# Two-layer modulated trunk with retention, gated convolution, feed-forward and final norm

A Trainium2 kernel in Tile, and a series of changes to it. Each change is traced through the code, then its result is given.

The kernel carries 256 tokens of width 2048 through a retention layer and a gated convolution layer, each followed by a gated feed-forward, with norms and gates modulated by a conditioning vector. Weights lie in DRAM in order of use as chunks of 128 by 2048; `fetch` loads a chunk into a `raw` slot and `prepare` splits it on the Scalar and Vector engines into high and low parts. `take` hands out one block per product, pops a spent piece from `ready` and prepares pieces ahead, while `order` asserts that the blocks come in sequence. Matmuls are issued in code order into eight PSUM banks, and modulation loads share the `raw` slots with the weight chunks. In the last feed-forward some row pairs use seven products in place of eight, with sums of tokens and differences of weights made beforehand.

## The inputs

The reference program's inputs, by name, type and shape:

~~~text
x: float32 [1, 256, 2048]
c: float32 [1, 2048]
positions: int32 [1, 256]
w_mod: float32 [2, 2048, 12288]
b_mod: float32 [2, 12288]
norm1_g: float32 [2, 2048]
norm2_g: float32 [2, 2048]
ret_w_in: float32 [1, 2048, 12288]
ret_w_out: float32 [1, 4096, 2048]
conv_w_in: float32 [1, 2048, 6144]
conv_w: float32 [1, 3, 2048]
conv_w_out: float32 [1, 2048, 2048]
gla_w_in: float32 [0, 2048, 6160]
gla_w_gate_up: float32 [0, 16, 1024]
gla_b_gate: float32 [0, 1024]
gla_w_out: float32 [0, 2048, 2048]
pool_w: float32 [0, 4, 512, 512]
pool_scale: float32 [0, 2048]
ffn_w_in: float32 [2, 2048, 11264]
ffn_w_out: float32 [2, 5632, 2048]
final_g: float32 [2048]
~~~

## The kernel

This version passes the check below. Parts that the changes do not touch are left out, as marked.

~~~python
import math
from contextlib import ExitStack
import numpy as np
import concourse.bass as bass
import concourse.tile as tile
from concourse import mybir
from concourse._compat import with_exitstack
F32 = mybir.dt.float32
F32R = mybir.dt.float32r
I32 = mybir.dt.int32
AF = mybir.ActivationFunctionType
ALU = mybir.AluOpType
PSUM = bass.MemoryType.PSUM
P = 128
D = 2048
S = 256
KT = D // P
DEPTH = 2
EPS = 1e-6
HEADS = 8
DK = 256
DV = 512
DFF = 5632
FT = DFF // P
CONV_W = 3
ROPE_BASE = 10000.0
CHUNK = 2048
HALF = 1024
SPANS = (((0, 1), (0, 2)), ((2, 3), (0, 6)), ((0, 1), (2, 10)), ((2, 3), (6, 12)), ((4,), (0, 16)))
HEAD_ORDER = (4, 0, 2, 1, 5, 3, 6, 7)
ROW_STEPS = (1.4, 2.0)
START_RAWS = 4
LEAD = 6
ROOTS_AT, SPREAD_AT = 1, 3
TAIL_ROWS = 6
IN_SEVEN, OUT_SEVEN, TURNS_AT, BESIDE_CB, BESIDE_SUMS = (3, 4, 6), ((2, 4, 6), (2, 4, 6)), 2, 40, 48
LAST_TILES = 20, 24
STORE_AT, LOAD_AT = 0, 2
LEAD_RET, LEAD_CONV, LEAD_FFN = 6, 4, 2
AHEAD = 2
MOD_LEAD = 64
MOST = 0.045
MOD_PRIO = -300
STEPS = (8, 8, 20)
RAW_BUFS = 4
PLACES = 5
LEFT, ENDS, EARLIER = 8, 2, 120
Q0, K0, V0, G0 = 0, HEADS * DK, 2 * HEADS * DK, 2 * HEADS * DK + HEADS * DV
SH1, SC1, GT1, SH2, SC2, GT2 = range(6)
class Group:
    def __init__(self, cols, width=P, ks=range(KT)):
        self.items = [c if isinstance(c, tuple) else (c, width) for c in cols]
        self.cols, self.ks = [c for c, _ in self.items], list(ks)
        self.n = sum(w for _, w in self.items) // P
    def blocks(self):
        return [(k, c, w) for k in self.ks for c, w in self.items]
    def uses(self):
        return [(self, k, c, w) for k in self.ks for c, w in self.items]
def ret_in_groups():
    qkg, v = [], []
    for h in range(HEADS):
        q = [Q0 + h * DK + i * P for i in range(2)]
        k = [K0 + h * DK + i * P for i in range(2)]
        qkg.append([q, k, [(G0 + h * DV, DV)]])
        v.append(Group([V0 + h * DV], DV))
    done = [0] * HEADS
    spans = []
    for heads, (a, b) in SPANS:
        assert all(done[h] == a for h in heads)
        for h in heads:
            done[h] = b
        spans.append(Group([c for h in heads for part in qkg[h] for c in part], ks=range(a, b)))
    rest = [[Group(c, ks=range(done[h], KT)) for c in qkg[h]] for h in range(HEADS)]
    return spans, list(zip(rest, v))
def led(cols):
    return [Group(cols[:LEAD])] + [Group([c]) for c in cols[LEAD:]]
def out_groups(parts, tail, lead):
    cols = [c * P for c in range(KT)]
    out = []
    for ks in parts:
        led = cols[:lead]
        out.append([Group(led, ks=ks[:-tail])] + [Group([c], ks=ks[-tail:]) for c in led])
        out[-1] += [Group([c], ks=ks) for c in cols[lead:]]
    return out
def halves(rows):
    n = rows // P // 2
    return [range(n), range(n, 2 * n)]
def head_rows():
    n = DV // P
    ks = [n * h + i for h in HEAD_ORDER for i in range(n)]
    return [ks[: len(ks) // 2], ks[len(ks) // 2 :]]
def conv_in_groups():
    return led([part * D + j * P for j in range(KT) for part in range(3)])
def ffn_in_groups():
    n = FT // 2
    cols = [[part * DFF + j * P for j in range(s * n, (s + 1) * n) for part in range(2)] for s in range(2)]
    return [led(cols[0]), [Group([c]) for c in cols[1]]]
RET_SPANS, RET_HEADS = ret_in_groups()
FIRST_KS = SPANS[0][1][1]
RET_OUT = out_groups(head_rows(), DV // P, LEAD_RET)
CONV_IN = conv_in_groups()
CONV_OUT = out_groups([range(KT)], 1, LEAD_CONV)[0]
FFN_IN = ffn_in_groups()
FFN_OUT = out_groups(halves(DFF), 2, LEAD_FFN)
class Seven:
    n = 2 * DV // P
    def __init__(self, cols, ks):
        self.cols, self.ks = cols, list(ks)
    def blocks(self):
        (a, b), (i, j) = self.cols, self.ks
        return [(i, a, DV), (i, b, DV), (j, b, DV), (j, a, DV)]
    def uses(self):
        return [(self, None, n, DV) for n in ("B22", "B21", "T1", "T3", "B11", "T2", "T4")]
def in_pairs(cols, rows, sevens):
    return [Seven(cols, r) if i in sevens else Group(cols, DV, ks=r) for i, r in rows]
def last_in():
    n, rows = LAST_TILES[0], [(i, [2 * i, 2 * i + 1]) for i in range(KT // 2)]
    cols = [part * DFF + j * P for j in range(n - 4, n) for part in range(2)]
    firsts = [Group(cols[:LEAD])] + [Group([c]) for c in cols[LEAD:]]
    fours = [[*range(0, n - 4, 4)], [*range(n, FT, 4)]]
    return firsts, [[in_pairs([j * P, DFF + j * P], rows, IN_SEVEN) for j in js] for js in fours]
def last_out(part):
    first, n = part * LAST_TILES[0], LAST_TILES[part]
    order = list(range(n // 2))
    if not part:
        a, b = order[-2:]
        order = order[:5] + [a, order[6], b, order[5], order[7]]
    rows = [(i, [first + 2 * i, first + 2 * i + 1]) for i in order]
    out = []
    for c in range(0, D, 2 * DV):
        cols, rest = [c, c + DV], 0
        if part and c + 2 * DV == D:
            rest = TAIL_ROWS // 2
        out.append(in_pairs(cols, rows[: len(rows) - rest], OUT_SEVEN[part]))
        if rest:
            out[-1] += [Group([col], DV, ks=[k for _, r in rows[-rest:] for k in r]) for col in cols]
    return out
LAST_FIRSTS, LAST_IN = last_in()
LAST_OUT = [last_out(part) for part in range(2)]
def in_use_order():
    for g in RET_SPANS:
        yield "ret_w_in", 0, g
    for n, h in enumerate(HEAD_ORDER):
        qkg, v = RET_HEADS[h]
        for g in qkg[:2] + [v] + qkg[2:]:
# ... lines 146 to 149 left out
    for layer in range(DEPTH):
# ... lines 151 to 155 left out
        for part in range(2):
            ins, outs = FFN_IN[part], FFN_OUT[part]
            if layer == DEPTH - 1:
                ins, outs = sum(LAST_IN[part], [] if part else LAST_FIRSTS), sum(LAST_OUT[part], [])
            for g in ins:
                yield "ffn_w_in", layer, g
            for g in outs:
                yield "ffn_w_out", layer, g
def laid_out(arrays):
    total = sum(g.n * P * len(g.ks) for _, _, g in in_use_order())
    out = np.empty((total // CHUNK, P, CHUNK), np.float32)
    at = 0
    for key, i, g in in_use_order():
        assert not isinstance(g, Seven) or at % CHUNK == 0
        for k, c, w in g.blocks():
            o = at % CHUNK
            out[at // CHUNK, :, o : o + w] = arrays[key][i, k * P : (k + 1) * P, c : c + w]
            at += w
    assert at == total and total % CHUNK == 0
    return out
def columns(v):
    return np.ascontiguousarray(v.reshape(-1, P).T)
def table():
    inv = ROPE_BASE ** -np.linspace(0.0, 1.0, DK // 2)
    gamma = 1.0 - 2.0 ** (-5.0 - np.arange(HEADS))
    lag = np.arange(S)[None, :] - np.arange(P)[:, None]
    decay = np.where(lag >= 0, gamma[:, None, None] ** np.maximum(lag, 0), 0.0) * DK**-0.5
    parts = [inv[:, None], np.eye(P), decay.transpose(1, 0, 2).reshape(P, HEADS * S)]
    return np.ascontiguousarray(np.concatenate(parts, axis=1).astype(np.float32))
@with_exitstack
def trunk(ctx: ExitStack, tc: tile.TileContext, x_in, c_in, pos_in, w_mod, cols_in, gain_in, tab_in, w_all, out):
    nc = tc.nc
    const = ctx.enter_context(tc.tile_pool(name="const", bufs=1))
    work = ctx.enter_context(tc.tile_pool(name="work", bufs=2))
    wpool = ctx.enter_context(tc.tile_pool(name="wpool", bufs=1))
    ps = ctx.enter_context(tc.tile_pool(name="ps", bufs=8, space=PSUM))
    serial = [0]
    def name(s):
        serial[0] += 1
        return f"{s}_{serial[0]}"
    def tmp(tag, shape=(P, S), dtype=F32, pool=work, bufs=None):
        return pool.tile(list(shape), dtype, tag=tag, name=name(tag), bufs=bufs)
    ctx.enter_context(tc.manual_schedule(engines={mybir.EngineType.PE}))
    ones = const.tile([P, P], F32, tag="ones", name="ones")
    nc.vector.memset(ones, 1.0)
    cb = const.tile([P, D], F32, tag="cb", name="cb")
    const.tile([P, BESIDE_CB], F32, tag="beside_cb", name="beside_cb")
    x4 = [const.tile([P, 4, S], F32, tag=f"x{i}", name=f"x{i}") for i in range(0, KT, 4)]
    x = [t[:, j, :] for t in x4 for j in range(4)]
    n_cols = cols_in.shape[1]
    cols = const.tile([P, n_cols], F32, tag="cols", name="cols")
    at = [0]
    def taken(n):
        at[0] += n
        return cols[:, at[0] - n : at[0]]
# ... lines 211 to 214 left out
    tab = const.tile([P, 1 + P], F32, tag="tab", name="tab")
    inv_freq, ident = tab[:, 0:1], tab[:, 1 : 1 + P]
    half = const.tile([P, 2], F32, tag="half", name="half")
    nc.vector.memset(half, -0.5)
    flat = [v.rearrange("p a b -> p (a b)") for v in x4]
    differences = flat[2]
    mod_a = [[const.tile([P, KT], F32, tag=f"a{l}{i}", name=f"a{l}{i}") for i in range(2)] for l in range(DEPTH)]
    mod_s = [[const.tile([P, KT], F32, tag=f"s{l}{i}", name=f"s{l}{i}") for i in range(2)] for l in range(DEPTH)]
    mod_g = [[const.tile([P, KT], F32, tag=f"g{l}{i}", name=f"g{l}{i}") for i in range(2)] for l in range(DEPTH)]
    def mod_raw(t, pool=wpool, bufs=RAW_BUFS):
        raw = pool.tile([P, CHUNK], F32, tag="raw", name=name("raw"), bufs=bufs)
        nc.sync.dma_start(raw, w_mod[t])
        return raw
    def modulation(layer, which, j):
        t = layer * 6 * KT + which * KT + j
        raw = mod_raw(t)
        total = tmp("msum", (P, 1), bufs=4)
        with tc.high_priority(offset=MOD_PRIO):
# ... lines 233 to 244 left out
    for layer in range(DEPTH):
        order = [GT1, SC2, SH2, GT2] if layer == 0 else [SC1, SH1, GT1, SC2, SH2, GT2]
        todo += [(layer, which, j) for which in order for j in range(KT)]
    n_mod = len(todo)
    todo.reverse()
    first = RET_SPANS[0].n * FIRST_KS
    early = sum(g.n * len(g.ks) for g in RET_SPANS)
    plan_mod = [(early, 0), (1024, 18), (1984, 49), (5184, n_mod)]
    units, allowed = [0], [0.0]
    def paced(n):
        units[0] += n
        due = 0
        for (a, i), (b, j) in zip(plan_mod, plan_mod[1:]):
            if units[0] >= a:
                due = min(j, i + (units[0] - a) * (j - i) // (b - a))
        allowed[0] = min(allowed[0] + n * MOST, 2.0) if n <= 64 else 0.0
        while todo and n_mod - len(todo) < due and allowed[0] >= 1.0:
            allowed[0] -= 1.0
            modulation(*todo.pop())
    def needed(layer, which, last=KT - 1):
        while any(m[:2] == (layer, which) and m[2] <= last for m in todo):
            modulation(*todo.pop())
    groups = [g for _, _, g in in_use_order()]
    order = [use for g in groups for use in g.uses()]
    order.reverse()
    ready, place, raws, fetched, n_fetched = [], [None], [], [], [0]
    in_seven, n = set(), 0
    for g in groups:
        if isinstance(g, Seven):
            in_seven.add(n // CHUNK)
        n += g.n * P * len(g.ks)
    pieces = [(i, p) for i in range(w_all.shape[0]) for p in ((2, 3, 4, 5) if i in in_seven else (0, 1))]
    def fetch():
        raw = wpool.tile([P, CHUNK], F32, tag="raw", name=name("raw"), bufs=RAW_BUFS)
        nc.sync.dma_start(raw, w_all[n_fetched[0]])
        n_fetched[0] += 1
        fetched.append(raw)
    def prepare(between=None):
        if prepared[0] == len(pieces):
            return
        _, piece = pieces[prepared[0]]
        prepared[0] += 1
        if piece in (0, 2):
            if not fetched:
                fetch()
            raws[:] = [fetched.pop(0)]
            while first <= units[0] < early and len(fetched) < RAW_BUFS - 1 and n_fetched[0] < w_all.shape[0]:
                fetch()
        whole = raws[0]
        b = [whole[:, i : i + DV] for i in range(0, CHUNK, DV)]
        raw = whole[:, :HALF] if piece in (0, 4) else whole[:, HALF:]
        if piece == 2:
            nc.vector.tensor_tensor(differences, whole[:, DV : 3 * DV], whole[:, : 2 * DV], op=ALU.subtract)
        elif piece == 3:
            raw = differences
        elif piece == 4:
            nc.vector.tensor_tensor(b[1], b[2], differences[:, :DV], op=ALU.subtract)
        elif piece == 5:
            nc.vector.tensor_tensor(b[3], b[3], b[1], op=ALU.subtract)
            raw = b[3]
        width, at = raw.shape[1], HALF * (taken_places[0] % PLACES)
        taken_places[0] += 1
        hi, lo = [t[:, at : at + width] for t in split_weights]
        nc.scalar.copy(hi, raw)
        if between:
            between()
        nc.vector.tensor_tensor(lo, raw, hi.bitcast(F32), op=ALU.subtract)
        ready.append((hi, lo, width))
    taken_places = [0]
    split_weights = [
        wpool.tile([P, PLACES * HALF], F32R, tag=tag, name=tag) for tag in ("hi", "lo")
    ]
    prepared = [0]
    def fits():
        return prepared[0] < len(pieces) and len(ready) + 1 <= PLACES
    def take(group, k, col, width=P):
        assert order.pop() == (group, k, col, width)
        i = place[0] or 0
        if i == 0:
            if place[0] == 0:
                ready.pop(0)
            while len(ready) < 1 + AHEAD * (units[0] >= first) or units[0] >= early and fits():
                n = len(ready)
                prepare()
                if len(ready) == n:
                    break
        place[0] = (i + width) % ready[0][2]
        return [t[:, i : i + width] for t in ready[0][:2]]
    def bank():
        return ps.tile([P, 2, S], F32, tag="bank", name=name("bank"))
    asides, since = [], [0]
    def ticked(n):
        since[0] += n
        if asides and since[0] >= asides[0][0]:
            asides.pop(0)[1]()
            since[0] = 0
    def product(g, act, base=0, before=None, banks=None, last=True):
        fresh = not banks
        banks = banks or [bank() for _ in g.cols]
        for k in g.ks:
            if before:
                before(k)
            h = act[k - base]
            for c, pt in zip(g.cols, banks):
                hi, lo = take(g, k, c)
                nc.tensor.matmul(
                    pt, hi, h, start=fresh and k == g.ks[0], stop=False, skip_group_check=True
                )
                nc.tensor.matmul(
                    pt[:, 1, :], lo, h[:, 0, :], start=False, stop=last and k == g.ks[-1], skip_group_check=True
                )
            ticked(len(g.cols))
        paced(len(g.cols) * len(g.ks))
        return banks
    def thrice(o, x, w, first, last):
        (hi, lo), (w_hi, w_lo) = x, w
        nc.tensor.matmul(o, hi, w_hi, start=first, stop=False)
        nc.tensor.matmul(o, hi, w_lo, start=False, stop=False)
        nc.tensor.matmul(o, lo, w_hi, start=False, stop=last)
    def half_of(h, t):
        return [h[:, i, t * P : (t + 1) * P] for i in range(2)]
    def by_token(banks, hi, lo, h, first, last, halves=range(2)):
        for t in halves:
            thrice(banks[t], half_of(h, t), (hi, lo), first, last)
    def packed(g, act, base=0, before=None, between=None, banks=None):
        banks = banks or [bank() for _ in range((g.n + 1) // 2)]
# ... lines 371 to 393 left out
    def summed(pt, dst=None, at=slice(0, S)):
        low = tmp("low", bufs=2)
        nc.scalar.copy(low[:, at], pt[:, 1, at])
        dst = tmp("sum", bufs=4) if dst is None else dst
        nc.vector.tensor_tensor(dst, pt[:, 0, at], low[:, at], op=ALU.add)
        return dst
    def split(dst, src, at=slice(None)):
        nc.scalar.copy(dst[:, 0, at], src)
        nc.vector.tensor_tensor(dst[:, 1, at], src, dst[:, 0, at].bitcast(F32), op=ALU.subtract)
    def squares(acc, t, tag="acc"):
        if acc is None:
            acc = tmp(tag, bufs=1)
            nc.scalar.activation(acc, t, AF.Square)
        else:
            sq = tmp("sq", bufs=2)
            nc.scalar.activation(sq, t, AF.Square)
            nc.vector.tensor_tensor(acc, acc, sq, op=ALU.add)
        return acc
# ... lines 412 to 422 left out
    def norm_roots(pt, n):
        return roots_of(pt[:, 0, 0:2], n)
    def roots_of(total, n):
        r = tmp("rs", (P, 2), bufs=4)
        nc.vector.tensor_scalar(r, total, 1.0 / n, EPS, op0=ALU.mult, op1=ALU.add)
        r2 = tmp("rs", (P, 2), bufs=4)
        nc.gpsimd.tensor_tensor(r2, r, half, op=ALU.pow)
        return r2
    def norm_spread(r):
        pb = bank()
        for t in range(2):
            nc.tensor.matmul(
                pb[:, 0, t * P : (t + 1) * P], r[:, t : t + 1].to_broadcast([P, P]), ident, start=True, stop=True
            )
        return pb[:, 0, :]
    def rstd(accs, n):
        return norm_spread(norm_roots(norm_sums(accs), n))
    def scaled(j, rb, layer, norm):
        u = tmp("u", bufs=3)
        nc.vector.scalar_tensor_tensor(
            u, x[j], mod_a[layer][norm][:, j : j + 1], rb, op0=ALU.mult, op1=ALU.mult
        )
        return u
    def shifted(h, u, j, layer, norm):
        shift = mod_s[layer][norm][:, j : j + 1]
        nc.scalar.activation(h[:, 0, :], u, AF.Identity, bias=shift)
        nc.vector.scalar_tensor_tensor(
            h[:, 1, :], u, shift, h[:, 0, :].bitcast(F32), op0=ALU.add, op1=ALU.subtract
        )
    def modulated(h, j, rb, layer, norm):
        shifted(h, scaled(j, rb, layer, norm), j, layer, norm)
    hpool = ctx.enter_context(tc.tile_pool(name="hpool", bufs=1))
    hpool.tile([P, LEFT], F32, tag="aside", name="aside")
    h_all = hpool.tile([P, (KT + 1) * (ENDS + 2 * S)], F32R, tag="h", name="h")
    hpool.tile([P, 88], F32, tag="beside", name="beside")
    def rows_at(o):
        return [
            h_all[:, o + 2 * S * j : o + 2 * S * (j + 1)].rearrange("p (a b) -> p a b", a=2) for j in range(KT)
        ]
    h = rows_at(EARLIER)
    raw_all = h_all.rearrange("p (k n) -> p k n", k=KT + 1)[:, :KT, :]
    def scaled_only(layer, norm, j):
        needed(layer, SC2 if norm else SC1, j)
        a = mod_a[layer][norm][:, j : j + 1]
        high, low = raw_all[:, j, ENDS : ENDS + S], raw_all[:, j, ENDS + S :]
        nc.scalar.activation(high, x[j], AF.Identity, scale=a)
        nc.vector.scalar_tensor_tensor(low, x[j], a, high.bitcast(F32), op0=ALU.mult, op1=ALU.subtract)
    def normed(accs, layer, norm, g):
# ... lines 471 to 477 left out
        def more(n):
            while made[0] < n:
                modulated(h[made[0]], made[0], root, layer, norm)
                made[0] += 1
# ... lines 482 to 507 left out
        return [lambda dst=None, pt=pt: total(pt, dst) for pt in banks]
    def output(groups, act, which, last, after=None, base=None):
        layer, gate = which[0], mod_g[which[0]][which[1] == GT2]
        first, *groups = groups
# ... lines 512 to 531 left out
    with ExitStack() as inner:
        rm = inner.enter_context(tc.tile_pool(name="rmid", bufs=1))
        def angles():
            both = rm.tile([P, 2, S], I32, tag="mid17", name=name("angles"))
# ... lines 536 to 548 left out
            def angle():
                nc.vector.tensor_copy(ang, pos)
                nc.vector.tensor_scalar(ang, ang, inv_freq, None, op0=ALU.mult)
            def turns(turn):
                nc.vector.tensor_scalar(k, ang, 1.0 / two_pi, turn, op0=ALU.mult, op1=ALU.add)
                nc.vector.tensor_scalar(k, k, magic, None, op0=ALU.add)
                nc.vector.tensor_scalar(k, k, -magic, None, op0=ALU.add)
            def rest_of(dst, shift):
                r = ang
                for part in parts:
                    nc.vector.scalar_tensor_tensor(dst, k, -part, r, op0=ALU.mult, op1=ALU.add)
                    r = dst
                if shift:
                    nc.vector.tensor_scalar(r, r, shift, None, op0=ALU.add)
                nc.vector.tensor_scalar(r, r, 3.1415925, -3.1415925, op0=ALU.min, op1=ALU.max)
            def functions():
                for dst in (sin, cos):
                    nc.scalar.activation(dst, dst, AF.Sin)
# ... lines 567 to 570 left out
        sin = rm.tile([P, S], F32, tag="sin", name="sin")
        cos = rm.tile([P, S], F32, tag="cos", name="cos")
        ahead = {}
        free, tag_of = [f"mid{n}" for n in range(20)], {}
        def rm_tile(key, dtype=F32):
            tag_of[key] = free.pop(0)
            return rm.tile([P, 2, S], dtype, tag=tag_of[key], name=name("rm"))
        def held(key, pt):
            if key in ahead:
                nc.vector.tensor_tensor(ahead[key], ahead[key], pt, op=ALU.add)
            else:
                ahead[key] = rm_tile(key)
                nc.scalar.copy(ahead[key], pt)
        with tc.tile_pool(name="start", bufs=1) as sp:
            raws_of, totals = {}, {}
            def loaded(which, k):
                if k < KT:
                    raws_of[which, k] = mod_raw(which * KT + k, sp, START_RAWS)
            def reduced(which, k):
                if k < KT:
                    raw = raws_of.pop((which, k))
                    total = totals[which, k] = tmp("msum", (P, 1), bufs=4)
                    nc.vector.scalar_tensor_tensor(raw, raw, 1.0, cb, op0=ALU.mult, op1=ALU.mult, accum_out=total)
            def column(which, k):
                dst = (mod_a if which == SC1 else mod_s)[0][0][:, k : k + 1]
                if which == SC1:
                    scale, bias = gain[0][0][:, k : k + 1], gain_1[:, k : k + 1]
                else:
                    scale, bias = 1.0, b_mod[:, which * KT + k : which * KT + k + 1]
                nc.scalar.activation(dst, totals.pop((which, k)), AF.Identity, bias=bias, scale=scale)
                return dst
            normed_x = {}
            def norm_two(i):
                t = normed_x[i] = rm.tile([P, 2, S], F32, tag=f"mid{18 + i % 2}", name=name("two"))
                both = x4[i // 2][:, 2 * (i % 2) : 2 * (i % 2) + 2, :]
                nc.vector.tensor_tensor(t, both, rb.unsqueeze(1).to_broadcast([P, 2, S]), op=ALU.mult)
            def row(k):
                a, b = (column(SC1, k), column(SH1, k)) if k else first_cols
                t = normed_x[k // 2][:, k % 2, :]
# ... lines 610 to 618 left out
            def both_reduced(k):
                reduced(SC1, k + 1)
                after_scale(k)
                ahead_of(k + 2)
            def after_scale(k):
                reduced(SH1, k + 1)
                if k % 2 == 0 and k + 2 < KT:
                    norm_two(k // 2 + 1)
            def ahead_of(k):
                loaded(SC1, k)
                loaded(SH1, k)
                if k < FIRST_KS + 2:
                    fetch()
            with tc.manual_schedule(engines={mybir.EngineType.DVE, mybir.EngineType.Activation}):
                c_row = sp.tile([1, D], F32, tag="raw", name=name("raw"), bufs=START_RAWS)
# ... lines 634 to 643 left out
                eps = const.tile([P, 1], F32, tag="eps", name="eps")
# ... lines 645 to 651 left out
                def silu(i):
                    nc.scalar.activation(cb[:, 2 * S * i : 2 * S * i + 2 * S], spread_c[i], AF.Silu)
                def square(i):
                    sq = [rm.tile([P, 2, S], F32, tag=f"mid{2 * i + n}", name=name("sq")) for n in range(2)]
                    for n in range(2):
                        nc.scalar.activation(sq[n], x4[i][:, 2 * n : 2 * n + 2, :], AF.Square)
                    return sq
                def added(a, b):
                    for n in range(2):
                        nc.vector.tensor_tensor(a[n], a[n], b[n], op=ALU.add)
# ... lines 662 to 670 left out
                gain_1 = const.tile([P, KT], F32, tag="gain1", name="gain1")
# ... lines 672 to 685 left out
                def before(k):
                    low = []
                    prepare(lambda: low.append(row(k)))
                    low[0]()
# ... lines 690 to 704 left out
            def more(n):
                while due and step[0] >= due[0][0]:
                    due.pop(0)[1]()
                step[0] += n / (2.0 * HEADS)
            def span(g):
                n = g.n // 2
                return packed(
                    g, h, before=lambda k: more(n), between=lambda k: more(n), banks=[bank() for _ in range(n)]
                )
# ... lines 714 to 727 left out
        rp = inner.enter_context(tc.tile_pool(name="rpool", bufs=1))
        def rope(s, tag, ours):
# ... lines 730 to 735 left out
            dst = rp.tile([P, 2, 2, S], F32R, tag=tag, name=name(tag))
# ... lines 737 to 739 left out
        def gate(s):
            g = rp.tile([P, 2, S], F32, tag="sg", name=name("sg"), bufs=2)
            nc.scalar.activation(g, s, AF.Silu)
            return g.rearrange("p a b -> p (a b)")
        def values(head, g):
            pts = packed(g, h)
            v = rp.tile([P, 2, 2, DV], F32R, tag="v", name=name("v"))
            for t, pt in enumerate(pts):
                o = pt.rearrange("p a b -> p (a b)")
                nc.scalar.copy(v[:, t, 0, :], o)
                nc.vector.tensor_tensor(v[:, t, 1, :], o, v[:, t, 0, :].bitcast(F32), op=ALU.subtract)
            return v
        def scores(head, q, k):
            decay = rp.tile([P, S], F32, tag="decay", name=name("decay"), bufs=1)
            nc.sync.dma_start(decay, tab_in[:, 1 + P + head * S : 1 + P + (head + 1) * S])
            both = []
            for jt in range(2):
# ... lines 757 to 770 left out
                sp = rp.tile([P, 2, n], F32R, tag=f"sp{jt}", name=name("sp"))
# ... lines 772 to 774 left out
        def mixed(head, both, v, sg):
            total = tmp("osum", (P, 2), bufs=2)
            pts, os = [], []
            def outputs(t):
# ... lines 779 to 786 left out
                sq = rp.tile([P, DV], F32, tag="o", name=name("sq"), bufs=2)
                nc.scalar.activation(sq, pt, AF.Square, accum_out=total[:, t : t + 1])
            def normed_outputs():
                r = roots_of(total, DV)
                for t, pt in enumerate(pts):
                    o = rp.tile([P, DV], F32, tag="o", name=name("o"), bufs=2)
                    nc.vector.scalar_tensor_tensor(o, pt, r[:, t : t + 1], sg[t], op0=ALU.mult, op1=ALU.mult)
                    os.append(o)
            def last_outputs():
                outputs(1)
                normed_outputs()
# ... lines 798 to 823 left out
        def projections(head):
            q = rope(*pair(head, 0), "q", (head, 0) in ahead)
            k = rope(*pair(head, 1), "k", (head, 1) in ahead)
            v = values(head, RET_HEADS[head][1])
            sp = scores(head, q, k)
            sg = [gate(s) for s in pair(head, 2)]
            asides.extend(mixed(head, sp, v, sg))
            since[0] = 0
        def ret_out(part, last):
            after = (lambda j: scaled_only(0, 1, j)) if last else None
            acc = output(RET_OUT[part], mid, (0, GT1), last, after, base=0)
            assert not asides
            for n in range(len(mid)):
                if ("mid", n) in tag_of:
                    free.append(tag_of.pop(("mid", n)))
            return acc
# ... lines 840 to 846 left out
    mpool = mixing.enter_context(tc.tile_pool(name="mpool", bufs=1))
    def sums(g):
        (pt,) = product(g, h)
        return lambda dst=None: summed(pt, dst)
    def silu_times(a, b, g1, m):
        s = a()
        nc.scalar.activation(g1, s, AF.Silu)
        s = b()
        nc.vector.tensor_tensor(m, s, g1, op=ALU.mult)
    for part, groups in enumerate(FFN_IN):
        mid = [mpool.tile([P, 2, S], F32R, tag=f"mid{i}", name=name("mid")) for i in range(FT // 2)]
# ... lines 858 to 867 left out
    mid = [mpool.tile([P, 2, S], F32R, tag=f"mid{i}", name=name("mid")) for i in range(KT)]
    pending, done = [], 0
    for i, g in enumerate(CONV_IN):
        pending += [sums(g)] if i else normed(acc, 1, 0, g)
        while len(pending) >= 3:
            pb, pc, pu = pending[:3]
            pending = pending[3:]
            j = done
            b, c, u = pb(tmp("bsum", pool=mpool, bufs=2)), pc(), pu()
            cu = tmp("cu", (P, CONV_W - 1 + S), pool=mpool, bufs=2)
            nc.vector.memset(cu[:, : CONV_W - 1], 0.0)
            nc.vector.tensor_tensor(cu[:, CONV_W - 1 :], c, u, op=ALU.mult)
            y = tmp("y", pool=mpool, bufs=2)
            nc.vector.tensor_scalar(y, cu[:, 0:S], conv_w[0][:, j : j + 1], None, op0=ALU.mult)
            for i in range(1, CONV_W):
# ... lines 883 to 890 left out
    mpool = ctx.enter_context(tc.tile_pool(name="last", bufs=1))
    dram = ctx.enter_context(tc.tile_pool(name="dram", bufs=1, space=bass.MemoryType.DRAM))
    mpool.tile([P, 120], F32, tag="apart", name="apart")
    h = rows_at(EARLIER)
    def mids(n):
        return [mpool.tile([P, 2, 2, S], F32R, tag=f"mid{i}", name=name("mid")) for i in range(n // 2)]
    first_mid = mids(max(LAST_TILES))[: LAST_TILES[0] // 2]
    xt = [mpool.tile([P, D], F32, tag=f"xt{t}", name=f"xt{t}") for t in range(2)]
    def at(v, c):
        return v[:, c * DV : (c + 1) * DV]
    def turn(t, c):
        pt = bank().rearrange("p a b -> p (a b)")
        for j in range(4):
            nc.tensor.transpose(pt[:, j * P : (j + 1) * P], x[4 * c + j][:, t * P : (t + 1) * P], ident)
        nc.scalar.copy(at(xt[t], c), pt)
    needed(1, GT2)
    in_cb = const.tile([P, D], F32R, tag="cb", name="in_cb")
    tokens_sums = [
        [v.rearrange("p (i n) -> p i n", i=2)] for v in (in_cb[:, : 6 * P], in_cb[:, 6 * P : 12 * P])
    ] + [[mpool.tile([P, 2, 3 * P], F32R, tag="sums_of_tokens", name="sums_of_tokens")]]
    single_sums = [in_cb[:, n * P : (n + 2) * P].rearrange("p (i n) -> p i n", i=2) for n in (12, 14)]
    def tokens_sums_of(a11, a21, a12, a22, third, others):
        u = tmp("u512", (P, DV), pool=mpool, bufs=3)
        s1, s2, s4, s3 = [u[:, n * P : (n + 1) * P] for n in range(4)]
        nc.vector.tensor_tensor(s3, a11, a21, op=ALU.subtract)
        nc.vector.tensor_tensor(s1, a21, a22, op=ALU.add)
        nc.vector.tensor_tensor(s2, s1, a11, op=ALU.subtract)
        nc.vector.tensor_tensor(s4, a12, s2, op=ALU.subtract)
        split(third, s3)
        n = 3 * P // len(others)
        for i, dst in enumerate(others):
            split(dst, u[:, i * n : (i + 1) * n])
    def parts(both):
        return [both[:, i, t * P : (t + 1) * P] for i in range(2) for t in range(2)]
    in_sums = {}
    def made_in_sums():
        tmp("beside_sums", (P, BESIDE_SUMS), bufs=1)
        for tag, n in (("u", 3), ("low", 2), ("sum", 4)):
            single_sums.extend(tmp(tag, (P, 2, P), F32R, bufs=n) for _ in range(n))
        for i in IN_SEVEN:
            both = tmp("u512", (P, 2, S), pool=mpool, bufs=3)
            for n in range(2):
                k = 2 * i + n
                high, low = [h[k].bitcast(F32)[:, v, :] for v in range(2)]
                nc.vector.tensor_tensor(both[:, n, :], high, low, op=ALU.add)
            in_sums[i] = [single_sums.pop() for _ in range(3)]
            tokens_sums_of(*parts(both), h[2 * i][:, :, P:], in_sums[i])
    def three(v):
        return [v[0][:, :, n * P : (n + 1) * P] for n in range(3)] if len(v) == 1 else v
    turns = [lambda t=t, c=c: turn(t, c) for c in range(4) for t in range(2)]
    gate_of = [at(flat[c // 2], c % 2) for c in range(4)]
    gain_of = []
    gate_row = dram.tile([KT, P], F32, tag="gate_row", name="gate_row")
    def gate_stored():
        needed(1, GT2)
        pt = bank()
        nc.tensor.transpose(pt[:KT, 0, :P], mod_g[1][1], ident)
        row = tmp("row", (KT, P), pool=mpool, bufs=1)
        nc.scalar.copy(row, pt[:KT, 0, :P])
        nc.sync.dma_start(gate_row, row)
    def spread():
        whole = gate_row.rearrange("a b -> (a b)").unsqueeze(0)
        for i in range(2):
            o = slice(i * D // 2, (i + 1) * D // 2)
            nc.sync.dma_start(flat[i], whole[:, o].broadcast_to([P, D // 2]))
    total = mpool.tile([P, 2, 4], F32, tag="total", name="total")
    sums_of = mpool.tile([P, 2], F32, tag="sums", name="sums")
    def flat_bank():
        return bank().rearrange("p a b -> p (a b)")
    def gated(t, c, v, priority):
        xs = at(xt[t], c)
        with tc.high_priority(offset=priority):
            nc.vector.tensor_tensor(v, v, gate_of[c], op=ALU.mult)
            nc.vector.tensor_tensor(xs, xs, v, op=ALU.add)
    def added(t, c, pt, last):
        u, xs = tmp("u512", (P, DV), pool=mpool, bufs=3), at(xt[t], c)
        nc.vector.tensor_tensor(u, pt, gate_of[c], op=ALU.mult)
        nc.vector.tensor_tensor(xs, xs, u, op=ALU.add)
# ... lines 969 to 973 left out
        if c == 2:
            some = sums_of[:, t : t + 1]
            nc.gpsimd.tensor_tensor(some, total[:, t, 0:1], total[:, t, 1:2], op=ALU.add)
            nc.gpsimd.tensor_tensor(some, some, total[:, t, 2:3], op=ALU.add)
            nc.gpsimd.tensor_scalar(some, some, 1.0 / D, EPS, op0=ALU.mult, op1=ALU.add)
    def sevens(g, act, base, sums, ours, banks, first, last):
        s1, s2, s4 = [[v[:, n, :] for n in range(2)] for v in sums]
        (a11, s3), (a12, a22) = [[half_of(act[k - base], t) for t in range(2)] for k in g.ks]
        p1, p5, p6, p7 = [(b, first, last) for b in banks]
        for use, x, (o, a, z) in zip(g.uses(), (s4, a12, s1, s3, a11, s2, a22), (
            (ours[0, 1], False, False), (ours[0, 0], False, False), p5, p7, p1, p6, (ours[1, 0], False, False)
        )):
            thrice(o, x, take(*use), a, z)
            if use[2] in ("B21", "T3", "T2"):
                paced(4)
        paced(4)
    def mixed_sums(banks):
        p1, p5, p6, p7 = banks
        u1, u3 = at(flat[3], 0), at(flat[3], 1)
        u2, u4 = [tmp("u512", (P, DV), pool=mpool, bufs=3) for _ in range(2)]
        nc.scalar.copy(u1, p1)
        nc.vector.tensor_tensor(u2, p6, u1, op=ALU.add)
        nc.vector.tensor_tensor(u3, p7, u2, op=ALU.add)
        nc.vector.tensor_tensor(u4, p5, u3, op=ALU.add)
        nc.vector.tensor_tensor(u2, p5, u2, op=ALU.add)
        return {(0, 0): u1, (1, 0): u3, (1, 1): u4, (0, 1): u2}
    def stored(t):
# ... lines 1001 to 1006 left out
        for i in range(2):
# ... lines 1008 to 1011 left out
            else:
                nc.vector.tensor_scalar(b, b, root, None, op0=ALU.mult)
            o = slice(2 * DV * i, 2 * DV * (i + 1))
            nc.sync.dma_start(out[t, :, o], xt[t][:, o])
    waiting = []
    def gathered(groups, act, base, sums, beside=None, mixed=None):
        ours = {(t, j): flat_bank() for t in range(2) for j in range(2)}
        banks, n = [], len(sums)
        for i, g in enumerate(groups):
            if beside:
                beside(i)
            if i == TURNS_AT and waiting:
                waiting.pop(0)()
            if isinstance(g, Seven):
                n -= 1
                banks = banks or [flat_bank() for _ in range(4)]
                of = sums[(g.ks[0] - base) // 2]
                sevens(g, act, base, of, ours, banks, n == len(sums) - 1, n == 0)
                if not n:
                    extra = mixed_sums(banks)
                    if mixed:
                        mixed(extra)
                continue
            if len(g.cols) == 1:
                tail = TAIL_ROWS if g is groups[-1] else 0
                late, j = [], g.cols[0] // DV % 2
                for k in g.ks:
                    weights = take(g, k, *g.items[0])
                    rows = (act[k - base], False, k == g.ks[-1])
                    if tail:
                        late.append((*weights, *rows))
                    else:
                        by_token([ours[t, j] for t in range(2)], *weights, *rows)
                    paced(g.n)
                for t in range(2):
                    for args in late:
                        by_token([ours[t, j] for t in range(2)], *args, halves=[t])
                    added(t, g.cols[0] // DV, ours[t, j], True)
                    if tail:
                        stored(t)
                continue
            for k in g.ks:
                for j, item in enumerate(g.items):
                    ends = i == 0 and k == g.ks[0], g is groups[-1] and k == g.ks[-1]
                    by_token([ours[t, j] for t in range(2)], *take(g, k, *item), act[k - base], *ends)
                paced(g.n)
        return ours, extra
    def last_input(groups, pairs, seven):
        ours, extra = gathered(groups, h, 0, in_sums)
        for (t, j), pt in ours.items():
            nc.vector.tensor_tensor(extra[t, j], pt, extra[t, j], op=ALU.add)
        ms = []
        for t in range(2):
            m = extra[t, 0]
            nc.scalar.activation(m, m, AF.Silu)
            nc.vector.tensor_tensor(m, m, extra[t, 1], op=ALU.mult)
            ms.append(m)
        def turned():
            for n, (dst, of) in enumerate(zip(pairs, seven)):
                pt = bank()
                for i in range(2):
                    for t, m in enumerate(ms):
                        c = slice((2 * n + i) * P, (2 * n + i + 1) * P)
                        nc.tensor.transpose(pt[:, i, t * P : (t + 1) * P], m[:, c], ident)
                if of is not None:
                    both = tmp("u512", (P, 2, S), pool=mpool, bufs=3)
                    nc.scalar.copy(both, pt)
                nc.scalar.copy(dst[:, :, 0, :], pt)
                nc.vector.tensor_tensor(dst[:, :, 1, :], pt, dst[:, :, 0, :].bitcast(F32), op=ALU.subtract)
                if of is not None:
                    tokens_sums_of(*parts(both), dst[:, 0, :, P:], of)
        waiting.append(turned)
    def last_output(part, c, groups, act, base):
        final = part and c
        def beside(i):
            if not part and not c and i == STORE_AT:
                gate_stored()
            if not part and not c and i == LOAD_AT:
                spread()
            if part and not c and i == LOAD_AT:
                last_gain = hpool.tile([P, D], F32, tag="h", name="last_gain")
                nc.sync.dma_start(last_gain, gain_in.broadcast_to([P, D]))
                gain_of.extend(at(last_gain, v) for v in range(4))
        def mixed(extra):
            for (t, j), v in extra.items():
                gated(t, c + j, v, 0)
        sums = {i: three(v) for i, v in zip(OUT_SEVEN[part], tokens_sums)}
        ours, extra = gathered(groups, act, base, sums, beside, mixed if final else None)
        if final:
            return
# ... lines 1102 to 1136 left out
def kernel(**inputs):
# ... lines 1138 to 1155 left out
    aps = {
        k: nc.dram_tensor(k, v.shape, mybir.dt.from_np(v.dtype), kind="ExternalInput").ap() for k, v in arrays.items()
    }
    out = nc.dram_tensor("out", (2, P, D), F32, kind="ExternalOutput").ap()
# ... lines 1160 to 1169 left out
~~~

## The check

Each version is built for the chip and then run in the instruction-level simulator with its race detector on. The run must end, and the outputs must be finite and agree with the reference within bounds. A version can fail by a data race (a PSUM bank conflict among them), a semaphore race, a deadlock, NaN or inf, wrong values, a read of memory that it has not written, or a refusal by the build. The simulator fills memory that was never written with NaN and refuses most reads of bytes that still belong to an earlier tile. Tile gives a tile its slot at its first write; tiles of one tag take their slots in the order in which the code first writes them, while other ready work may be reordered; a deadlock over slots is found when the kernel is built.

## Change 1, to the kernel above

~~~diff
--- before.py
+++ after.py
@@ -42,8 +42,8 @@
 MOST = 0.045
 MOD_PRIO = -300
 STEPS = (8, 8, 20)
-RAW_BUFS = 4
-PLACES = 5
+RAW_BUFS = 3
+PART_BUFS = 3
 LEFT, ENDS, EARLIER = 8, 2, 120
 Q0, K0, V0, G0 = 0, HEADS * DK, 2 * HEADS * DK, 2 * HEADS * DK + HEADS * DV
 SH1, SC1, GT1, SH2, SC2, GT2 = range(6)
@@ -110,7 +110,7 @@
         (a, b), (i, j) = self.cols, self.ks
         return [(i, a, DV), (i, b, DV), (j, b, DV), (j, a, DV)]
     def uses(self):
-        return [(self, None, n, DV) for n in ("B22", "B21", "T1", "T3", "B11", "T2", "T4")]
+        return [(self, None, n, DV) for n in ("B11", "T2", "B22", "B21", "T1", "T3", "T4")]
 def in_pairs(cols, rows, sevens):
     return [Seven(cols, r) if i in sevens else Group(cols, DV, ks=r) for i, r in rows]
 def last_in():
@@ -187,7 +187,7 @@
     nc = tc.nc
     const = ctx.enter_context(tc.tile_pool(name="const", bufs=1))
     work = ctx.enter_context(tc.tile_pool(name="work", bufs=2))
-    wpool = ctx.enter_context(tc.tile_pool(name="wpool", bufs=1))
+    wpool = ctx.enter_context(tc.tile_pool(name="wpool", bufs=PART_BUFS))
     ps = ctx.enter_context(tc.tile_pool(name="ps", bufs=8, space=PSUM))
     serial = [0]
     def name(s):
@@ -273,7 +273,11 @@
         if isinstance(g, Seven):
             in_seven.add(n // CHUNK)
         n += g.n * P * len(g.ks)
-    pieces = [(i, p) for i in range(w_all.shape[0]) for p in ((2, 3, 4, 5) if i in in_seven else (0, 1))]
+    halved = early * P // CHUNK
+    pieces = [
+        (i, p) for i in range(w_all.shape[0])
+        for p in ((2, 3, 4) if i in in_seven else (0, 1) if i < halved else (5,))
+    ]
     def fetch():
         raw = wpool.tile([P, CHUNK], F32, tag="raw", name=name("raw"), bufs=RAW_BUFS)
         nc.sync.dma_start(raw, w_all[n_fetched[0]])
@@ -284,7 +288,7 @@
             return
         _, piece = pieces[prepared[0]]
         prepared[0] += 1
-        if piece in (0, 2):
+        if piece in (0, 2, 5):
             if not fetched:
                 fetch()
             raws[:] = [fetched.pop(0)]
@@ -292,38 +296,36 @@
                 fetch()
         whole = raws[0]
         b = [whole[:, i : i + DV] for i in range(0, CHUNK, DV)]
-        raw = whole[:, :HALF] if piece in (0, 4) else whole[:, HALF:]
-        if piece == 2:
+        raw, at = whole, 0
+        if piece in (0, 1):
+            raw = whole[:, piece * HALF : (piece + 1) * HALF]
+            at = piece * HALF
+        elif piece == 2:
             nc.vector.tensor_tensor(differences, whole[:, DV : 3 * DV], whole[:, : 2 * DV], op=ALU.subtract)
+            nc.vector.tensor_tensor(b[1], b[2], differences[:, :DV], op=ALU.subtract)
         elif piece == 3:
             raw = differences
         elif piece == 4:
-            nc.vector.tensor_tensor(b[1], b[2], differences[:, :DV], op=ALU.subtract)
-        elif piece == 5:
             nc.vector.tensor_tensor(b[3], b[3], b[1], op=ALU.subtract)
-            raw = b[3]
-        width, at = raw.shape[1], HALF * (taken_places[0] % PLACES)
-        taken_places[0] += 1
-        hi, lo = [t[:, at : at + width] for t in split_weights]
+            raw, at = b[3], HALF
+        width = raw.shape[1]
+        if at == 0:
+            both[:] = [wpool.tile([P, CHUNK], F32R, tag=tag, name=name(tag)) for tag in ("hi", "lo")]
+        hi, lo = [t[:, at : at + width] for t in both]
         nc.scalar.copy(hi, raw)
         if between:
             between()
         nc.vector.tensor_tensor(lo, raw, hi.bitcast(F32), op=ALU.subtract)
         ready.append((hi, lo, width))
-    taken_places = [0]
-    split_weights = [
-        wpool.tile([P, PLACES * HALF], F32R, tag=tag, name=tag) for tag in ("hi", "lo")
-    ]
-    prepared = [0]
-    def fits():
-        return prepared[0] < len(pieces) and len(ready) + 1 <= PLACES
+    both = []
+    prepared, ahead_now = [0], [AHEAD]
     def take(group, k, col, width=P):
         assert order.pop() == (group, k, col, width)
         i = place[0] or 0
         if i == 0:
             if place[0] == 0:
                 ready.pop(0)
-            while len(ready) < 1 + AHEAD * (units[0] >= first) or units[0] >= early and fits():
+            while len(ready) < 1 + ahead_now[0] * (units[0] >= first):
                 n = len(ready)
                 prepare()
                 if len(ready) == n:
@@ -980,11 +982,11 @@
         s1, s2, s4 = [[v[:, n, :] for n in range(2)] for v in sums]
         (a11, s3), (a12, a22) = [[half_of(act[k - base], t) for t in range(2)] for k in g.ks]
         p1, p5, p6, p7 = [(b, first, last) for b in banks]
-        for use, x, (o, a, z) in zip(g.uses(), (s4, a12, s1, s3, a11, s2, a22), (
-            (ours[0, 1], False, False), (ours[0, 0], False, False), p5, p7, p1, p6, (ours[1, 0], False, False)
+        for use, x, (o, a, z) in zip(g.uses(), (a11, s2, s4, a12, s1, s3, a22), (
+            p1, p6, (ours[0, 1], False, False), (ours[0, 0], False, False), p5, p7, (ours[1, 0], False, False)
         )):
             thrice(o, x, take(*use), a, z)
-            if use[2] in ("B21", "T3", "T2"):
+            if use[2] in ("T2", "B21", "T3"):
                 paced(4)
         paced(4)
     def mixed_sums(banks):
~~~

The change replaces the `split_weights` ring with pooled `hi` and `lo` tiles, splits most chunks whole, reorders the seven products, and sets `RAW_BUFS` to 3. Two things are to be checked: whether every slot wait on `raw`, `hi` and `lo` can be met by work ordered before it, and whether `prepare`, `uses` and `sevens` pair the same weight block with each token operand.

A `hi` tile has 2048 columns. The first `halved` = 480 * 128 / 2048 = 30 chunks put pieces 0 and 1 into one tile; a `Seven` chunk puts piece 2 into one and pieces 3 and 4 into the next; any other chunk fills one as piece 5. `take` pops the spent piece and refills `ready` to 1 + 2, so a new tile begins with at most two pieces unread, in the two newest tiles. The slot it needs, three tiles back, was read by matmuls already written in the manual PE order; `lo` follows `hi`. The one group whose matmuls are held back in `late` is the last, and no piece is left to prepare by then. For `raw`, `fetched` is held to two and `raws[0]` is the third. Fetching ahead ends at 480 units, and pacing makes the first modulation due at 511. Chunks 32 and 33, the last two fetched ahead, are split by then, and a later chunk is fetched when `fetched` is empty, so the slots turn over.

Piece 2 sets `b[1]` to B22 - T1, so `whole` reads B11, T2, B22, B21; piece 3 is T1, T3 and piece 4 is T4. `uses` gives that order, and `sevens` lists a11, s2, s4, a12, s1, s3, a22 against it. All seven pairs agree.

Verdict: it passes the check.

Result: the version passed the check.

## Change 2, on top of change 1

~~~diff
--- before.py
+++ after.py
@@ -288,7 +288,7 @@
             return
         _, piece = pieces[prepared[0]]
         prepared[0] += 1
-        if piece in (0, 2, 5):
+        if piece in (0, 2):
             if not fetched:
                 fetch()
             raws[:] = [fetched.pop(0)]
~~~

The change takes piece 5 out of the condition under which `prepare` fetches a chunk and replaces `raws`. Two things are to be checked: whether `raws[0]` holds the chunk that `pieces` names whenever piece 5 is split, and whether the chunks popped from `fetched` stay in step with the blocks that `take` pops from `order`.

Chunks 0 to 29 are halves. When chunk 29 is popped, `units[0]` is under 480, so `prepare` fetches until `fetched` holds chunks 30 and 31. Piece 5 then pops nothing: `raws[0]` stays chunk 29, and every piece-5 split down to the first `Seven` reads that tile. The wrong chunk is split.

`fetched` stays at two while `order` advances, since the assertion compares group, row, column and width, not the data. The stale weights are a second fault, but the schedule stops earlier, when the kernel is built. All three `raw` slots are pinned: one by future piece-5 splits, two until a piece 2.

The first modulation in `todo` is layer 0's GT1, and its `mod_raw` waits for a `raw` slot. `output` binds `gate` to `mod_g[0][0]`, so the sums of `RET_OUT` stay in their banks: six led columns and two more fill all eight. The ninth column's first matmul in `product` waits for a bank, and PE order is manual. The three `hi` slots hold pieces for matmuls from there on, so the next `nc.scalar.copy(hi, raw)` waits. That copy reads chunk 29, whose slot the modulation awaits: a circle.

Verdict: it deadlocks.

Result: the version deadlocked.

~~~text
DeadlockException: Deadlock detected!
Tile last_gain_20586 (needed by I-20587, InstDMACopy from kernel.py::1095) is waiting for a slot of tag 'h' of pool 'hpool' (bufs=1); all of that tag's slots are held by h_97.
Tile raw_270_1988 (needed by I-1989, InstDMACopy from kernel.py::226) is waiting for a slot of tag 'raw' of pool 'wpool' (bufs=3); all of that tag's slots are held by raw_243_1656, raw_246_1700, raw_249_1744.
Tile decay_676_4602 (needed by I-4603, InstDMACopy from kernel.py::756) is waiting for a slot of tag 'decay' of pool 'rpool' (bufs=1); all of that tag's slots are held by decay_607_4189.
[cut]
~~~

## Change 3, on top of change 1

~~~diff
--- before.py
+++ after.py
@@ -33,7 +33,7 @@
 LEAD = 6
 ROOTS_AT, SPREAD_AT = 1, 3
 TAIL_ROWS = 6
-IN_SEVEN, OUT_SEVEN, TURNS_AT, BESIDE_CB, BESIDE_SUMS = (3, 4, 6), ((2, 4, 6), (2, 4, 6)), 2, 40, 48
+IN_SEVENS, OUT_SEVEN, TURNS_AT, BESIDE_CB, BESIDE_SUMS = ((3, 4, 5, 6), (3, 4, 6)), ((2, 4, 6), (2, 4, 6)), 2, 40, 48
 LAST_TILES = 20, 24
 STORE_AT, LOAD_AT = 0, 2
 LEAD_RET, LEAD_CONV, LEAD_FFN = 6, 4, 2
@@ -118,7 +118,8 @@
     cols = [part * DFF + j * P for j in range(n - 4, n) for part in range(2)]
     firsts = [Group(cols[:LEAD])] + [Group([c]) for c in cols[LEAD:]]
     fours = [[*range(0, n - 4, 4)], [*range(n, FT, 4)]]
-    return firsts, [[in_pairs([j * P, DFF + j * P], rows, IN_SEVEN) for j in js] for js in fours]
+    sevens = {j: IN_SEVENS[i % 2] for i, j in enumerate(sum(fours, []))}
+    return firsts, [[in_pairs([j * P, DFF + j * P], rows, sevens[j]) for j in js] for js in fours]
 def last_out(part):
     first, n = part * LAST_TILES[0], LAST_TILES[part]
     order = list(range(n // 2))
@@ -910,7 +911,9 @@
     tokens_sums = [
         [v.rearrange("p (i n) -> p i n", i=2)] for v in (in_cb[:, : 6 * P], in_cb[:, 6 * P : 12 * P])
     ] + [[mpool.tile([P, 2, 3 * P], F32R, tag="sums_of_tokens", name="sums_of_tokens")]]
-    single_sums = [in_cb[:, n * P : (n + 2) * P].rearrange("p (i n) -> p i n", i=2) for n in (12, 14)]
+    single_sums = [in_cb[:, n * P : (n + 2) * P].rearrange("p (i n) -> p i n", i=2) for n in (12, 14)] + [
+        mpool.tile([P, 2, P], F32R, tag="single", name="single")
+    ]
     def tokens_sums_of(a11, a21, a12, a22, third, others):
         u = tmp("u512", (P, DV), pool=mpool, bufs=3)
         s1, s2, s4, s3 = [u[:, n * P : (n + 1) * P] for n in range(4)]
@@ -929,7 +932,7 @@
         tmp("beside_sums", (P, BESIDE_SUMS), bufs=1)
         for tag, n in (("u", 3), ("low", 2), ("sum", 4)):
             single_sums.extend(tmp(tag, (P, 2, P), F32R, bufs=n) for _ in range(n))
-        for i in IN_SEVEN:
+        for i in IN_SEVENS[0]:
             both = tmp("u512", (P, 2, S), pool=mpool, bufs=3)
             for n in range(2):
                 k = 2 * i + n
@@ -947,7 +950,7 @@
         needed(1, GT2)
         pt = bank()
         nc.tensor.transpose(pt[:KT, 0, :P], mod_g[1][1], ident)
-        row = tmp("row", (KT, P), pool=mpool, bufs=1)
+        row = tmp("u512", (P, DV), pool=mpool, bufs=3)[:KT, :P]
         nc.scalar.copy(row, pt[:KT, 0, :P])
         nc.sync.dma_start(gate_row, row)
     def spread():
@@ -1059,7 +1062,8 @@
                 paced(g.n)
         return ours, extra
     def last_input(groups, pairs, seven):
-        ours, extra = gathered(groups, h, 0, in_sums)
+        used = [g.ks[0] // 2 for g in groups if isinstance(g, Seven)]
+        ours, extra = gathered(groups, h, 0, {i: in_sums[i] for i in used})
         for (t, j), pt in ours.items():
             nc.vector.tensor_tensor(extra[t, j], pt, extra[t, j], op=ALU.add)
         ms = []
~~~

The change alternates two sets of seven-product row pairs over the input tiles, adds a `single` tile, and takes `row` from `u512`. Two things are to be checked: whether the `h` rows that `made_in_sums` writes through `third` hold what `by_token` needs wherever pair 5 is a plain `Group`, and whether `single_sums` supplies three tiles per entry of `IN_SEVENS[0]` within SBUF.

`made_in_sums` calls `tokens_sums_of(*parts(both), h[2 * i][:, :, P:], in_sums[i])` for each `i` in (3, 4, 5, 6). `parts` gives a11 and a21 as the two token halves of row 2i, and `split(third, s3)` stores a11 - a21 over the second half. For pair 5, `h[10]` then holds s3 for tokens 128 to 255, and a21 is gone. A `Seven` wants exactly that: it unpacks `(a11, s3)` from the row.

The ten input tiles alternate, so 4, 12, 24, 32 and 40 take (3, 4, 6), and pair 5 there is a plain `Group`. `gathered` runs `by_token` on `act[k - base]` for both halves, and for k = 10 the second half multiplies its weights by a11 - a21 in place of a21. Both gate and value columns of those five tiles are wrong for tokens 128 to 255, and the error passes through `last_input` into the output.

The count at the second place is right: 2 views, one `single`, and 3 + 2 + 4 from `u`, `low` and `sum` make 12, which is three for each of four entries. The outputs carry wrong values in the second half of the tokens.

Verdict: it gives wrong values.

Result: the version gave wrong values.

~~~text
output 0 (1, 256, 2048): relative error 1.533e-01 (under 2e-2 is asked for); farthest at (0, 211, 1781): 9.426806449890137 for 3.085651159286499
~~~
